# A change to a kernel

A Trainium2 kernel in raw Bass. Each change is traced through the code before it is run; then its result is given, and at the end why.

## The inputs

From the reference program:

~~~python
D_MODEL = 1024
BATCH = 1
SEQ = 256
DEPTH = 2
D_MIX = D_MODEL
HEAD_DIM = 64
A_HEADS = 4
A_WIDTH = A_HEADS * HEAD_DIM
A_CHUNK = 128
B_HEADS = 8
B_DK = 64
B_DV = 64
B_WIDTH = B_HEADS * B_DV
B_CONV = 4
B_CHUNK = 64
C_HEADS = 4
C_DK = 32
C_DV = 64
C_KEY = C_HEADS * C_DK
C_WIDTH = C_HEADS * C_DV
C_RANK = 16
C_TAU = 16.0
C_CHUNK = 64
D_FF = 2816
ALPHA = (2.0 * DEPTH) ** 0.25
BETA_INIT = (8.0 * DEPTH) ** -0.25
EPS = 1e-5
SPLITS = (A_WIDTH, A_WIDTH,
          3 * B_WIDTH, B_WIDTH, B_HEADS, B_HEADS,
          C_KEY, C_KEY, C_WIDTH, C_WIDTH, C_RANK)
D_IN = sum(SPLITS)
DEPTH_2 = 1
MIX_WIDTH = D_MODEL
A_WIDTH_2 = MIX_WIDTH // 2
B_WIDTH_2 = MIX_WIDTH - A_WIDTH_2
A_HEADS_2 = A_WIDTH_2 // HEAD_DIM
B_HEADS_2 = B_WIDTH_2 // (2 * HEAD_DIM)
DIL_PATTERNS = ((128, 1), (512, 4), (2048, 16))
BAND_BLOCK = 128
Q_BLOCK = 128
N_EXPERTS = 32
TOP_K = 4
D_FF_2 = D_MODEL
SWIGLU_LIMIT = 7.0
SWIGLU_ALPHA = 1.702
MOE_BLOCK = 128
RMS_EPS = 1e-6
def setup_inputs(seed=0):
    out = dict(first_inputs(seed))
    for name, value in second_inputs(seed + 1).items():
        if name != "x":
            out[name + "_2"] = value
    return out
def setup_inputs(seed=0):
    import zlib
    import numpy as np
    out = dict(_drawn_inputs(seed))
    spreads = {}
    factors = {'sgu_ln_g': 5.6,
     'sgu_ln_b': 8.0,
     'gla_gate_up': 2.705,
     'gla_gate_b': 5.015,
     'gla_norm_g': 2.787,
     'norm1_g_2': 3.433,
     'a_q_norm_g_2': 8.0,
     'a_k_norm_g_2': 8.0,
     'b_q_norm_g_2': 6.852,
     'b_k_norm_g_2': 6.672,
     'lambda_q1_2': 62.232,
     'lambda_k1_2': 200.0,
     'lambda_q2_2': 3.185,
     'diff_norm_g_2': 4.298,
     'b_router_2': 17.279,
     'b_gate_up_2': 38.856,
     'b_down_2': 48.944,
     'norm2_g_2': 2.814}
    for name, (base, spread) in spreads.items():
        noise = np.random.default_rng([zlib.crc32(name.encode()), seed]).standard_normal(out[name].shape)
        drawn = base * np.exp(spread * noise) if base else spread * noise
        out[name] = jnp.asarray(drawn.astype(out[name].dtype))
    for name, factor in factors.items():
        out[name] = (out[name] * factor).astype(out[name].dtype)
    return out
~~~

## The kernel

This version passes the check below. Parts that the changes do not touch are left out, as marked.

~~~python
import math
from contextlib import ExitStack
import concourse.bass as bass
from concourse import mybir
F32 = mybir.dt.float32
ALU = mybir.AluOpType
ACT = mybir.ActivationFunctionType
# ... lines 8 to 14 stand in the diff
PASSES = ((0, 0), (0, 1), (1, 0))
NEVER = -1e30
def ds1(i):
    return bass.ds(i, 1)
class Words:
    def __init__(self, memory, start, end):
        self.memory, self.at, self.end = memory, start, end
    def take(self, n):
        a = self.at
        self.at += n
        assert self.at <= self.end, (self.at, self.end)
        return self.memory[:, a:a + n]
    def rest(self):
        return Words(self.memory, self.at, self.end)
class Chain:
    def __init__(self, engine, sem):
        self.engine, self.sem, self.n = engine, sem, 0
# ... lines 32 to 49 left out
class Chip:
    def __init__(self, nc, D, T):
        self.nc, self.D, self.T = nc, D, T
        self.KD, self.NT = D // P, T // P
        self.words = 53120
        words = 1900 + (2 * self.NT + 2) * D + self.KD * T + RING * SLOT
        at = -(-nc.sbuf_base // 32) * 32
        self.memory = nc.alloc_sbuf_tensor("memory", [P, words], F32)
        self.rounded = nc.alloc_sbuf_tensor_at("memory_rounded", [P, words], F32R, offset=at)
        self.psum = nc.alloc_psum_tensor("banks", [P, 8, 512], F32)
# ... lines 60 to 64 left out
        self.later = w.take(P)
# ... lines 66 to 79 left out
        self.xT = w.take(self.KD * T).rearrange("p (k t) -> p k t", k=self.KD)
# ... lines 81 to 83 left out
        self.tmp = w.take(self.NT * D).rearrange("p (t d) -> p t d", t=self.NT)
# ... lines 85 to 90 left out
        self.once = semaphores(nc, "once", EXTRA)
    def slot(self, n):
        return n % RING
    def arrived(self, pe, n):
        pe.wait_ge(self.full[self.slot(n)], 16 * (n // RING + 1))
    def issue(self, sp, loads, lo, hi):
        for n in range(lo, min(hi, len(loads))):
            if n >= RING:
                sp.wait_ge(self.used, n - RING + 1)
            src = loads[n]
            dst = self.ring[:, self.slot(n), 0:src.shape[1] * src.shape[2]]
            sp.dma_start(dst.rearrange("p (a b) -> p a b", a=src.shape[1]), src)\
              .then_inc(self.full[self.slot(n)], 16)
def fill(chip, bank, n):
    for _ in range(n):
# ... lines 106 to 143 left out
    for tt in range(chip.NT):
# ... lines 145 to 149 left out
def post_norm(chip, s, gamma_beta, y_done, skip, eps, free_bank, between):
    nc, D = chip.nc, chip.D
    H = D // 2
    x, tmp, st, gbT = chip.x, chip.tmp, chip.stats, chip.gbT
# ... lines 154 to 158 left out
    def vector(dve, chain):
# ... lines 160 to 166 left out
        def variance(tt):
            a = 32 * tt
            nc.vector.bn_aggr(st[:, a + 12:a + 14], st[:, a:a + 12]).then_inc(s["variance"], 1)
# ... lines 170 to 176 left out
        def last_blocks(tt, lo=4, hi=8):
# ... lines 178 to 199 left out
        for tt in range(2):
# ... lines 201 to 238 left out
def ffn_phase(chip, s, spent, l, loads, base, F, FT, gamma_beta, skip, room, b_ada, rows_before, mod_before, on_gpsimd=None, columns=()):
    nc, D, KD, NT = chip.nc, chip.D, chip.KD, chip.NT
    STEPS, C = F // FT, FT // P
    gate, hidden = (chip.tmp[:, i, :].rearrange("p (t n) -> p t n", t=NT)[:, :, 0:FT] for i in range(2))
# ... lines 243 to 248 left out
    psum = chip.psum
# ... lines 250 to 262 left out
    first = range(2, 5)
# ... lines 264 to 276 left out
    with nc.Block() as block:
# ... lines 278 to 294 left out
        def _(pe):
            def gate_up_plain(tt):
                for q in range(2):
# ... lines 298 to 300 left out
                    rows = chip.ring[:, chip.slot(n), :].rearrange("p (k n) -> p k n", k=KD)
# ... lines 302 to 305 left out
            def gate_up(ft, tt):
# ... lines 307 to 310 left out
                for k in range(KD):
                    for xp, wp in PASSES:
                        rows = pairs[:, ft % 2, wp, :, :].rearrange("p q (k n) -> p q k n", k=KD)[:, :, k, :]
# ... lines 314 to 317 left out
            def turn(ft):
                pe.wait_ge(s["hidden"], NT * ft + NT)
                if ft >= 2:
                    pe.wait_ge(s["hidden_low"], ft - 1)
                for tt in range(NT):
                    for c in range(C):
                        j = tt * C + c
                        m = nc.tensor.transpose(psum[:, TURN + ft % 2, j * P:j * P + P],
                                                hidden[:, tt, c * P:c * P + P], chip.ident)
                m.then_inc(s["turned"], 1)
            def product(ft, tt, c, hp, wp, h):
                rows = down_rows[:, ft % 2, wp, :].rearrange("p (c n) -> p c n", c=C)
# ... lines 330 to 337 left out
            def down(ft):
                pe.wait_ge(s["hidden_low"], ft + 1)
                pe.wait_ge(chip.used, base + load_y(ft) + 1)
                last = ft == STEPS - 1
# ... lines 342 to 378 left out
        def _(act):
# ... lines 380 to 391 left out
            for ft in range(STEPS):
                silu(ft, 1)
                tiles = of_step(ft)
# ... lines 395 to 410 left out
        def _(dve):
# ... lines 412 to 425 left out
            def product(ft, tt):
# ... lines 427 to 438 left out
            for ft in range(STEPS):
                product(ft, 1)
                tiles = of_step(ft)
# ... lines 442 to 460 left out
def masks(chip, pool, chain):
    nc = chip.nc
    keep_where = nc.gpsimd.affine_select
    for m in (chip.chunk, chip.chunk_ones, chip.later):
        last = nc.gpsimd.memset(m, 1.0)
    chain(last)
    for m, cols in ((chip.chunk.rearrange("p (c n) -> p c n", c=2), 64), (chip.chunk_ones, P)):
        chain(keep_where(out=m, in_=m, compare_op=ALU.is_ge, fill=0.0, base=0,
                         pattern=[[-64, 2], [0, cols]], channel_multiplier=1))
        chain(keep_where(out=m, in_=m, compare_op=ALU.is_ge, fill=0.0, base=63,
                         pattern=[[64, 2], [0, cols]], channel_multiplier=-1))
    chain(nc.gpsimd.tensor_copy(chip.chunk_col, chip.chunk[:, 0:P:64]))
    chain(keep_where(out=chip.incl, in_=chip.chunk, compare_op=ALU.is_ge, fill=0.0, base=0,
                     pattern=[[1, P]], channel_multiplier=-1))
    chain(keep_where(out=chip.later, in_=chip.chunk, compare_op=ALU.is_gt, fill=0.0, base=0,
                     pattern=[[-1, P]], channel_multiplier=1))
# ... lines 477 to 491 left out
        chain(keep_where(out=m, in_=m, compare_op=ALU.is_ge, fill=0.0, base=0,
                         pattern=[[-2 * half, P // (2 * half)], [0, half]], channel_multiplier=1))
        chain(keep_where(out=m, in_=m, compare_op=ALU.is_ge, fill=0.0, base=half - 1,
                         pattern=[[2 * half, P // (2 * half)], [0, half]], channel_multiplier=-1))
# ... lines 496 to 498 left out
    chain(keep_where(out=m, in_=m, compare_op=ALU.is_ge, fill=0.0, base=0,
                     pattern=[[-32, 4], [0, 64]], channel_multiplier=1))
    chain(keep_where(out=m, in_=m, compare_op=ALU.is_ge, fill=0.0, base=31,
                     pattern=[[32, 4], [0, 64]], channel_multiplier=-1))
def constants(chip, s, x_in, c_in, loads):
    nc, NT = chip.nc, chip.NT
    c_rows = chip.norm_gb[0:8, 0, 0:P]
    with nc.Block() as block:
# ... lines 507 to 535 left out
        def block_of(tt, j):
            return (chip.xT[:, 4 * j:4 * j + 4, tt * P:tt * P + P],
                    chip.psum[:, 2 * tt + j, :].rearrange("p (k n) -> p k n", k=4))
# ... lines 539 to 554 left out
A_W, B_W, C_K, C_V = 256, 512, 128, 256
QKV0, Z0, M0, D_IN = 512, 2048, 2560, 3360
MT = (D_IN - M0) // 2
WIN_TILES = [("tokens", M0, MT), ("tokens", M0 + MT, MT),
# ... lines 559 to 562 left out
H_A, H_Z, H_M = 0, 512, 1024
H_COL = {M0: H_M, M0 + MT: H_M + MT, 0: H_A, Z0: H_Z}
BETA, DECAY, CQ, CK, CV, CR, CG = (H_M + v for v in (0, 8, 16, 144, 272, 528, 784))
# ... lines 566 to 576 left out
    for _, c0, n in WIN_TILES:
# ... lines 578 to 581 left out
def mix_phase(chip, s, spent, l, loads, base, par, gamma_beta, skip, room, rows_before, mod_before):
    nc, D, KD, NT = chip.nc, chip.D, chip.KD, chip.NT
    psum, ident = chip.psum, chip.ident
# ... lines 585 to 620 left out
    S = w.take(512).rearrange("p (b g v) -> p b g v", b=2, g=4)
# ... lines 622 to 627 left out
    rows, parT = w.take(P), w.take(52)
    bpar, gnorm = take3(2, 8), take3(2, 64)
    gate_up, gate_b, glowT = w.take(P), w.take(P), take3(NT, P)
    sp, spa, lg = take3(NT, 136), take3(NT, 136), take3(NT, 136)
# ... lines 632 to 646 left out
    with nc.Block() as block:
# ... lines 648 to 664 left out
        def _(pool):
# ... lines 666 to 687 left out
            for tt in range(NT):
                gate = h[:, tt, H_Z:H_Z + 512].rearrange("p (h v) -> p h v", h=8)
                nc.gpsimd.tensor_tensor(gate, gate, each_block(gnorm[:, 0, :], 8), ALU.mult).then_inc(s["gate_z"], 1)
        @block.tensor
        def _(pe):
            mm = nc.tensor.matmul
            def unit(n, k0=0, k1=KD):
                t, half = divmod(n, 2)
                kind, c0, cols = WIN_TILES[t]
# ... lines 697 to 746 left out
            def cumulate():
                pe.wait_ge(s["lg"], 1)
                for tt in range(NT):
                    bank = psum[:, 7 - tt, :]
# ... lines 751 to 985 left out
        def _(act):
            copy, func = nc.scalar.copy, nc.scalar.activation
            def evac(n):
                t, half = divmod(n, 2)
                kind, c0, cols = WIN_TILES[t]
# ... lines 991 to 1112 left out
        def _(dve):
# ... lines 1114 to 1173 left out
            def squares(tt):
# ... lines 1175 to 1177 left out
            def gated(tt):
# ... lines 1179 to 1182 left out
                gate = h[:, tt, H_Z:H_Z + 512].rearrange("p (g o v) -> p o g v", g=4, o=2)
                tt_op(gate, gate, split_heads(ob[:, tt, :, :]), ALU.mult).then_inc(s["b_out"], 1)
            def spatial_norm():
                dve.wait_ge(s["sgu_dev"], 1)
                for tt in range(NT):
                    v, st = h[:, tt, A_W:2 * A_W], sgst[:, tt, :]
# ... lines 1189 to 1273 left out
            for tt in range(NT):
# ... lines 1275 to 1277 left out
                gate = h[:, tt, CR:CR + 256].rearrange("p (h v) -> p h v", h=4)
# ... lines 1279 to 1368 left out
        self.acc = w.take(chip.NT * chip.D).rearrange("p (t d) -> p t d", t=chip.NT)
WIDE = 3 * P
N_OUT = 4
UNITS = 24
STEPS = 4
ALL = 2 * STEPS
def gate_up_pair(w_gate_up, e, j):
    return w_gate_up[0:1, ds1(e), 2 * j * P:2 * j * P + 2 * P, :].rearrange("a e (p c) n -> (a e p) (c n)", p=P)
def gate_up_rows(w_gate_up, e, k):
    j, c = divmod(k, 2)
    return gate_up_pair(w_gate_up, e, j)[:, c * SLOT:c * SLOT + SLOT]
def down_quad(w_down, e, j):
    return w_down[0:1, ds1(e), 4 * j * P:4 * j * P + 4 * P, :].rearrange("a e (p c) n -> (a e p) (c n)", p=P)
# ... lines 1382 to 1390 stand in the diff
def attend_loads(chip, w_in, w_out):
    project = [w_in[0:1, half * 4 * P:(half + 1) * 4 * P, t * 512:(t + 1) * 512]
               .rearrange("a (k p) n -> p (a k) n", p=P) for t in range(6) for half in range(2)]
    output = [w_out[0:1, 2 * P * i:2 * P * i + 2 * P, :].rearrange("a (k p) n -> p (a k) n", p=P)
              for i in range(N_OUT)]
    return project, output
SPLIT_WORDS = 4 * SLOT
PARTS_WORDS = SPLIT_WORDS + 2 * SLOT
class AttendRoom:
    def __init__(self, chip, parts, later, words, routed):
# ... lines 1401 to 1403 left out
        self.gate1 = self.b_down = chip.norm_gb[:, 0, :]
        w = Words(words, 0, words.shape[1])
        take3 = lambda a, b: w.take(a * b).rearrange("p (a b) -> p a b", a=a)
        self.proj = take3(chip.NT, 3072)
        self.gatesT = w.take(chip.T)
        at = w.at
# ... lines 1410 to 1415 left out
        last = words[:, at + 2 * SLOT:at + 3 * SLOT]
# ... lines 1417 to 1422 left out
        self.st, self.hst = w.take(32), w.take(192)
        self.wr = take3(8, NE)
        self.br, self.cst = w.take(NE), w.take(NE)
        self.ones, self.before = w.take(P), w.take(P)
        self.gains = w.take(4)
# ... lines 1428 to 1435 stand in the diff
PIECES = ((0, P), (P, WIDE))
def attend_phase(chip, s, spent, routed, room, par, loads, base, n_project, b_down, mod_row, w_gate_up, b_gate_up, w_down, rows_before):
    nc, D, KD, NT = chip.nc, chip.D, chip.KD, chip.NT
    psum, ident = chip.psum, chip.ident
    (norm1, a_q, a_k, b_q, b_k, lq1, lk1, lq2, lk2, diff_g, norm2, w_router, b_router) = par
    proj, st, hst, lam4 = room.proj, room.st, room.hst, room.lam4
# ... lines 1442 to 1447 left out
    squares = chip.tmp.rearrange("p t (k n) -> p (t k) n", k=4)
    halves = [slice(64 * c, 64 * c + 64) for c in range(2)]
# ... lines 1450 to 1455 left out
    o_ss = lambda i: hst[:, 168 + 2 * i:170 + 2 * i]
# ... lines 1457 to 1460 left out
    o_rows = lambda n: proj[:, :, 1536 * (n // STEPS) + P * (n % STEPS):][:, :, 0:P]
    with nc.Block() as block:
        @block.sync
        def _(sp):
# ... lines 1465 to 1480 left out
            for dst, src in small:
                sp.dma_start(dst, src).then_inc(s["small"], 16)
            for dst, src in thin:
                sp.dma_start(dst, src, allow_slow_non_contiguous=True).then_inc(s["small"], 16)
            chip.issue(sp, loads, base + RING, base + RING + 4)
            sp.wait_ge(s["x_final"], NT)
            sp.dma_start(room.gate1, mod_row[0:1, 2 * D:3 * D].to_broadcast([P, D])).then_inc(s["gate1"], 16)
            for r in range(0, P, NE):
                sp.dma_start(bias_raw[r:r + NE, :].rearrange("e (g n) -> e g n", g=2),
                             b_gate_up[0:1, :, :].rearrange("a e (g h n) -> (a e) h g n", g=2, h=2)[:, (r // NE) % 2, :, :])\
# ... lines 1491 to 1515 stand in the diff
            sel = nc.gpsimd.affine_select
            pool.sem_clear(spent)
            nc.gpsimd.iota(room.distance[:, 0:P], pattern=[[-1, P]], base=0, channel_multiplier=1)
# ... lines 1519 to 1547 left out
        def _(pe):
# ... lines 1549 to 1559 left out
            def unit(u):
# ... lines 1561 to 1564 left out
                first = True
                for j in range(2):
# ... lines 1567 to 1569 left out
                    for tt in range(NT):
                        for xp, wp in PASSES:
                            rows = split[:, u % 4, wp, :].rearrange("p (k n) -> p k n", k=2)
# ... lines 1573 to 1576 left out
                            first = False
                m.then_inc(s["split_used"], 1)
            def turn_heads(n):
# ... lines 1580 to 1582 left out
                bank = (4, 6, 0, 2)[n]
# ... lines 1584 to 1587 left out
            def score(n):
# ... lines 1589 to 1594 left out
                if n == 5:
                    pe.wait_ge(s["mixT"], 1)
# ... lines 1597 to 1602 left out
            def turn_w(n):
                if n < STEPS:
                    pe.wait_ge(s["exp"], n + 1)
                else:
                    pe.wait_ge(s["w"], n - STEPS + 1)
# ... lines 1608 to 1611 left out
            def pv(n):
# ... lines 1613 to 1622 left out
                m.then_inc(s["pv"], 1)
            def turn_a():
                pe.wait_ge(s["o"], STEPS)
# ... lines 1626 to 1628 left out
                m.then_inc(s["mix_turned"], 1)
            def turn_b(i):
                pe.wait_ge(s["d_out"], i + 1)
                pe.wait_ge(s["scored"], STEPS + 3 + i % 2)
                if i >= 2:
                    pe.wait_ge(s["mixT"], i)
                for tt in range(NT):
                    m = nc.tensor.transpose(psum[:, pair(STEPS + i) + 1, tt * P:tt * P + P], o_rows(STEPS + i)[:, tt, :], ident)
                m.then_inc(s["mix_turned"], 1)
            def output(k, tts=(0, 1), parts=(0, 1)):
                n = OUT + k // 2
                if tts[0] == 0 or parts == (0,):
                    chip.arrived(pe, n)
                    pe.wait_ge(s["mixT"], 1 if k < STEPS else k - STEPS + 2)
# ... lines 1643 to 1716 left out
            def turn_x(tt, h):
                pe.wait_ge(s["x_new"], 1 if tt == 0 else 2 + h)
# ... lines 1719 to 1737 left out
            logits(1, 1).then_inc(s["r_mm"], 1)
# ... lines 1739 to 1751 left out
        def _(act):
# ... lines 1753 to 1760 left out
            def x_lead(k):
                act.wait_ge(s["ht"], k + 1)
                func(x_parts[:, 0, k, :], chip.xT[:, k, :], ACT.Identity, bias=shift1T[:, k:k + 1]).then_inc(s["x_lead"], 1)
            def evac(t):
                act.wait_ge(s["split_used"], 4 * t + 4)
                bank = 2 * (t % 2)
                copy(proj[:, :, 512 * t:512 * t + 512], psum[:, bank:bank + 2, :]).then_inc(s["evac"], 1)
            def square_heads(n):
                act.wait_ge(s["evac"], (1, 2, 4, 5)[n])
                if n >= 2:
                    act.wait_ge(s["h_ss"], n - 1)
                func(head_squares(n), heads(n), ACT.Square).then_inc(s["sq_heads"], 1)
            def rms_heads(n):
                act.wait_ge(s["h_ss"], n + 1)
                func(head_rms(n), head_ss(n), ACT.Sqrt, bias=chip.eps[:, 2:3], scale=1 / HD).then_inc(s["h_rms"], 1)
            def take_keys(kind):
                act.wait_ge(s["heads_turned"], 2 * kind + 2)
                bank = (6, 2)[kind]
                copy(kT[kind].rearrange("p g (t n) -> p t g n", t=NT),
                     psum[:, bank:bank + 2, :].rearrange("p t (g n) -> p t g n", g=4)).then_inc(s["k_T"], 1)
            def exps(n):
                act.wait_ge(s["t_max"], n + 1)
                for c in range(2):
                    for tt, (a, b) in enumerate(PIECES):
                        i = 2 * c + tt
                        part = t_buf[:, n % 2, c, a:b]
                        m = func(part, part, ACT.Exp, scale=ATT_SCALE, bias=peak(n)[:, i:i + 1],
                                 accum_out=sums(n)[:, i:i + 1])
                m.then_inc(s["exp"], 1)
            def take_w(n):
                act.wait_ge(s["w_turned"], n + 1)
                if n >= 2:
                    act.wait_ge(s["pv"], n - 1)
                src = psum[:, pair(n):pair(n) + (2 if n < STEPS else 1), 0:WIDE]
                copy(wT[:, n % 2, 0:src.shape[1], :], src).then_inc(s["wT"], 1)
            def take_a():
                act.wait_ge(s["mix_turned"], 1)
                copy(chip.xT[:, 0:4, :].rearrange("p k (t n) -> p t k n", t=NT),
                     psum[:, 4:6, :].rearrange("p t (k n) -> p t k n", k=4)).then_inc(s["mixT"], 1)
            def take_b(i):
                act.wait_ge(s["mix_turned"], i + 2)
                copy(chip.xT[:, STEPS + i, :], psum[:, pair(STEPS + i) + 1, 0:chip.T]).then_inc(s["mixT"], 1)
# ... lines 1803 to 1809 stand in the diff
                func(o_rms(i), o_ss(i), ACT.Sqrt, bias=chip.eps[:, 2:3], scale=1 / P).then_inc(s["d_rms"], 1)
            func(squares[:, 0:4, :], chip.xT[:, 0:4, :], ACT.Square).then_inc(s["sq_act"], 1)
            lead(0)
            lead(1)
# ... lines 1814 to 1836 left out
            func(st[:, 20:22], st[:, 22:24], ACT.Exp).then_inc(s["lam_e"], 1)
# ... lines 1838 to 1865 left out
            copy(chip.bias_table[halves[0], :], bias_raw[halves[0], :]).then_inc(s["bias_lead"], 1)
            act.wait_ge(s["bias_lead"], 1)
            copy(chip.bias_low[halves[1], :], bias_raw[halves[1], :]).then_inc(s["bias_lead"], 1)
# ... lines 1869 to 1891 left out
            def first_blocks(tt):
                act.wait_ge(s["x_turned"], 2 * tt + 1)
                for k in range(4):
                    m = func(chip.xT[:, k, tt * P:tt * P + P], psum[:, 4 + 2 * tt, k * P:k * P + P], ACT.Identity,
                             scale=gain2T[:, k:k + 1])
# ... lines 1897 to 1903 stand in the diff
            square(1)
            act.wait_ge(s["n_ss"], 2)
            func(st[:, 2:4], st[:, 0:2], ACT.Sqrt, bias=chip.eps[:, 2:3], scale=1 / D).then_inc(s["n_rms"], 1)
            act.wait_ge(s["rank"], 1)
            for tt in range(NT):
                m = func(routed.gates[:, tt, :], room.logit[:, tt, 0:NE], ACT.Exp, bias=st[:, 10 + tt:11 + tt])
# ... lines 1910 to 1913 left out
        def _(dve):
# ... lines 1915 to 1940 left out
            def small_ones():
                dve.wait_ge(s["small"], 16 * SMALL)
                chain(tt_op(lam4[:, 0:4:2, :], lam4[:, 0:4:2, :], lam4[:, 1:4:2, :], ALU.mult))
                red(st[:, 22:24], lam4[:, 0:4:2, :], AX, ALU.add).then_inc(s["lam"], 1)
# ... lines 1945 to 1962 left out
            def sum_heads(n):
                dve.wait_ge(s["sq_heads"], n + 1)
                red(head_ss(n).rearrange("p (t h) -> p t h", t=NT),
                    head_squares(n).rearrange("p t (h d) -> p t h d", d=HD), AX, ALU.add).then_inc(s["h_ss"], 1)
# ... lines 1967 to 1974 left out
            def take_queries(kind):
                dve.wait_ge(s["heads_turned"], 2 * kind + 1)
                bank = (4, 0)[kind]
# ... lines 1978 to 2009 left out
            def take_o(n):
                dve.wait_ge(s["pv"], n + 1)
                if n < STEPS:
                    chain(recip(sums(n), sums(n)))
                    for tt in range(NT):
                        src = psum[:, pair(n), 0:2 * P].rearrange("p (c t d) -> p c t d", c=2, t=NT)[:, :, tt, :]
# ... lines 2016 to 2028 left out
            tt_op(squares[:, 4:8, :], chip.xT[:, 4:8, :], chip.xT[:, 4:8, :], ALU.mult).then_inc(s["sq_dve"], 1)
# ... lines 2030 to 2117 left out
            norm_o(3)
            dve.wait_ge(s["bias_lead"], 2)
            tt_op(chip.bias_table[halves[1], :], bias_raw[halves[1], :], chip.bias_low[halves[1], :].bitcast(F32), ALU.subtract)
            dve.wait_ge(s["gate1"], 16)
# ... lines 2122 to 2129 stand in the diff
            def last_blocks(tt):
                dve.wait_ge(s["x_turned"], 2 * tt + 2)
                for k in range(4, 8):
                    m = ts(chip.xT[:, k, tt * P:tt * P + P], psum[:, 5 + 2 * tt, (k - 4) * P:(k - 3) * P],
# ... lines 2134 to 2141 left out
            dve.wait_ge(s["r_mm"], 1)
# ... lines 2143 to 2164 left out
CAP = 64
ACC, GATE_BANK, UP_BANK, Y_BANK, SHARED_BANK = 0, 4, 5, 6, 7
EXPERTS = ("gates tables_turned gatesT down_rows xe_low chain picked gu_read g_ready sig gated hidden sel back back_turned back_out gathered rows_out rows_turned xe "
           "turned act ye scat last_half down_bias tables scat_first first_rows last_rows")
def reach(eng, sem, value):
    if not isinstance(value, int) or value > 0:
        eng.wait_ge(sem, value)
def first_experts_loads(w_gate_up):
    return [gate_up_rows(w_gate_up, 0, k).unsqueeze(1) for k in range(RING)]
D_EXPERT = 1024
HALF = D_EXPERT // 2
EXPERT_WORDS = 2 * CAP + 256 + 256 + 3 * HALF + 2 * 8 * CAP + HALF + 3
LATE_WORDS = 2048 + 256 + 256 + 1 + 4 * 1024 + 256 + NE + 1 + 6 * SLOT + 2 * P
class ExpertRoom:
    def __init__(self, chip, words, attend):
        self.double, self.more, self.once = attend.double, attend.more, attend.once
        w = Words(words, 0, EXPERT_WORDS)
        take3 = lambda a, b: w.take(a * b).rearrange("p (a b) -> p a b", a=a)
        self.bias = chip.bias_table.rearrange("p (g n) -> p g n", g=2)
        self.pick, self.halves, self.rows = chip.bias_pick, chip.bias_halves, chip.bias_rows
        self.sel = take3(chip.NT, CAP)
        self.back = take3(chip.NT, P)
        self.scatterT = take3(chip.NT, P)
        self.gate, self.up, self.sig = (w.take(HALF) for _ in range(3))
        self.xeT, self.actT = take3(8, CAP), take3(8, CAP)
        self.ye = self.xe = w.take(HALF)
class LateRoom:
    def __init__(self, chip, words):
        w = Words(words, 0, words.shape[1])
        self.bias_row, self.bias = w.take(2048), chip.norm_gb.rearrange("p s d -> p (s d)")
        self.sel = w.take(256).rearrange("p (t n) -> p t n", t=2)
        self.idle = w.take(1)
        self.sig = w.take(1024)
        self.gate, self.up, self.ye = (w.take(1024) for _ in range(3))
        self.selT = w.take(256).rearrange("p (t n) -> p t n", t=2)
        self.rows_of_e = w.take(256).rearrange("p (t n) -> p t n", t=2)
        self.places = w.take(2 * P).rearrange("p (a n) -> p a n", a=2)
        self.xeT, self.actT = chip.xT[:, :, 0:P], chip.xT[:, :, P:2 * P]
        rest = w.take(6 * SLOT).rearrange("p (s n) -> p s n", s=6)
        self.rows = [chip.ring[:, i, :] for i in range(6)] + [rest[:, i, :] for i in range(6)]
# ... lines 2205 to 2211 stand in the diff
def experts_phase(chip, s, spent, base, routed, room, gatesT, b_down_rows, b_down, w_gate_up, b_gate_up, w_down, out):
    nc, D, KD, NT = chip.nc, chip.D, chip.KD, chip.NT
    psum, ident = chip.psum, chip.ident
    G8, D4 = KD, KD // 2
    LAST = NE - 1
    first_turn = lambda e: isinstance(e, int) and e == 0
    outside = lambda e: isinstance(e, int) and e == -1
    CYCLE = 2 * RING
    assert LOADS == CYCLE and CYCLE - G8 == D4
    def number(e, j):
# ... lines 2222 to 2235 stand in the diff
    def slot(e, j):
        i = once(e, j)
        if i is not None:
            return room.once[i]
        p = in_cycle(e, j)[0]
        return chip.ring[:, chip.slot(base + p), :] if p < RING else room.more[p - RING]
    def full(e, j):
        i = once(e, j)
        if i is not None:
            return chip.once[i]
        p = in_cycle(e, j)[0]
        return chip.full[chip.slot(base + p)] if p < RING else chip.more[p - RING]
    def filled(e, j):
        if once(e, j) is not None:
            return 16
        p, turn, beyond = in_cycle(e, j)
        first = 16 * ((base + p) // RING + 1) if p < RING else 16
# ... lines 2253 to 2257 left out
    def both(e, j):
# ... lines 2259 to 2261 left out
        i = chip.slot(base + p)
# ... lines 2263 to 2267 left out
            return full(e, j), 16 * ((base + p) // RING + alone_so_far) if p < RING else 16 * alone_so_far
        if alone(e, j):
            return full(e, j), filled(e, j)
        return full(e, j - j % 2), filled(e, j - j % 2)
# ... lines 2272 to 2281 stand in the diff
        return room.xeT if isinstance(e, int) and e == LAST else room.actT
    halves = [slice(CAP * h, CAP * h + CAP) for h in range(2)]
    with nc.Block() as block:
        @block.sync
        def _(sp):
            down_rows = lambda e, k: down_pair(w_down, e, k)
            def load(e, j, src):
                if not isinstance(e, int) or number(e, j) >= CYCLE:
                    sp.wait_ge(chip.used, emptied(e, j))
                sp.dma_start(slot(e, j), src).then_inc(full(e, j), 16)
            def load_both(e, j, src):
                sp.wait_ge(chip.used, emptied(e, j + 1))
                sp.dma_start(both(e, j), src).then_inc(full(e, j), 16)
            def turn(e):
                if isinstance(e, int) and e == LAST:
                    for k in range(G8):
                        load(LAST, k, gate_up_rows(w_gate_up, LAST, k))
                    for k in range(D4):
                        load(LAST, G8 + k, down_rows(LAST - 1, k))
                    return
# ... lines 2302 to 2325 stand in the diff
                load(NE, k, down_rows(LAST, k))
            sp.wait_ge(chip.used, emptied(NE, D4 - 1))
            for c, sem in enumerate((full(NE, D4 - 1), s["last_half"])):
                part = slice(c * D_EXPERT, c * D_EXPERT + D_EXPERT)
                sp.dma_start(slot(NE, D4 - 1)[:, part], down_rows(LAST, D4 - 1)[:, part]).then_inc(sem, 16)
# ... lines 2331 to 2338 left out
        def _(pe):
            mm = nc.tensor.matmul
            def gate_up(e, tiles, between=None, later=None):
                pe.wait_ge(s["xe"], e + 1)
# ... lines 2343 to 2350 left out
                for k in tiles:
                    pe.wait_ge(*landed(e, k))
                    rows = slot(e, k)
                    for bank, c0 in ((GATE_BANK, 0), (UP_BANK, D_EXPERT)):
                        for h in range(2):
                            m = mm(psum[halves[h], bank, :], rows_in(e)[:, k, :],
                                   rows[:, c0 + h * HALF:c0 + h * HALF + HALF], start=False, stop=True,
# ... lines 2358 to 2361 left out
                    if k == 5 and later:
                        later()
            def down(e, j0, tiles=range(D4), bank=Y_BANK):
                if tiles[0] == 0:
                    pe.wait_ge(s["act"], e)
# ... lines 2367 to 2380 stand in the diff
                return isinstance(e, int) and e == NE and i == D4 - 1
            def turn_back(e):
                pe.wait_ge(s["back"], e)
                pe.wait_ge(s["act"], e)
# ... lines 2385 to 2394 left out
            def turn_rows(e):
# ... lines 2396 to 2399 left out
                for c in range(4):
                    bank = Y_BANK if outside(e) and c >= 2 else SHARED_BANK
# ... lines 2402 to 2414 left out
            def turn_hidden(e):
                pe.wait_ge(s["hidden"], e + 1)
                if isinstance(e, int) and e == LAST:
                    pe.wait_ge(s["back_out"], LAST)
                else:
                    pe.wait_ge(s["xe"], e + 2)
# ... lines 2421 to 2424 left out
            def scatter(e):
                pe.wait_ge(s["ye"], e)
# ... lines 2427 to 2441 left out
            def turn(e):
                gate_up(e, range(AHEAD if isinstance(e, int) and e == 1 else 0, G8), lambda: middle(e))
                turn_rows(e)
                down(e, G8)
                turn_hidden(e)
                scatter(e)
# ... lines 2448 to 2450 left out
            add_x(chip, 1, 0)
            gate_up(0, range(G8), lambda: middle(0), lambda: turn_rows(0))
            add_x(chip, 1, 1)
            fill(chip, Y_BANK, 1)
# ... lines 2455 to 2470 stand in the diff
            turn_hidden(LAST)
            down(LAST, G8, (2, 3))
            down(NE, 0, (0,), GATE_BANK)
            scatter(LAST)
# ... lines 2475 to 2478 left out
        def _(act):
# ... lines 2480 to 2491 left out
            def take_gathered(e):
# ... lines 2493 to 2498 left out
                m.then_inc(s["xe"], 1)
            def sigmoid(e):
                act.wait_ge(s["g_ready"], e + 1)
                nc.scalar.activation(room.sig, room.gate, ACT.Sigmoid, scale=1.702).then_inc(s["sig"], 1)
# ... lines 2503 to 2523 left out
            copy(routed.acc[:, 0, 0:512], psum[:, 0, :]).then_inc(s["first_rows"], 1)
            act.wait_ge(s["scat"], NE)
            copy(routed.acc[:, 1, 0:512], psum[:, 2, :]).then_inc(s["last_rows"], 1)
        @block.vector
        def _(dve):
# ... lines 2529 to 2543 left out
            def weights_of_tokens():
                chain = Chain(dve, s["chain"])
                st = chip.stats
# ... lines 2547 to 2549 left out
                tt_op(routed.gates, routed.gates, each_col(st[:, 40:42], NE), ALU.mult).then_inc(s["gates"], 1)
# ... lines 2551 to 2560 left out
            def pick(e):
                ts(room.pick, room.halves, room.rows[:, ds1(e)], None, ALU.mult).then_inc(s["picked"], 1)
            def activate(e):
                dve.wait_ge(chip.used, taken(e, G8))
                reach(dve, s["turned"], e)
                ts(room.gate, psum[:, GATE_BANK, :], 7.0, None, ALU.min).then_inc(s["g_ready"], 1)
                ts(room.up, psum[:, UP_BANK, :], 7.0, -7.0, ALU.min, ALU.max).then_inc(s["gu_read"], 1)
# ... lines 2568 to 2570 left out
                dve.wait_ge(s["sig"], e + 1)
                tt_op(room.gate, room.gate, room.sig, ALU.mult).then_inc(s["gated"], 1)
# ... lines 2573 to 2576 left out
            def take_down(e, done, bank=Y_BANK):
                dve.wait_ge(chip.used, done)
                reach(dve, s["scat"], e - 1)
                tt_op(room.ye, psum[:, bank, :], gate2, ALU.mult).then_inc(s["ye"], 1)
# ... lines 2581 to 2606 left out
            nc.vector.tensor_copy(routed.acc[:, 0, 512:1024], psum[:, 1, :]).then_inc(s["first_rows"], 1)
            dve.wait_ge(s["scat"], NE)
            nc.vector.tensor_copy(routed.acc[:, 1, 512:1024], psum[:, 3, :]).then_inc(s["last_rows"], 1)
LATE = ("chain l_gate l_added l_stored l_sel l_gathered l_xeT l_bias_row l_bias l_rows l_gu l_summed l_capped l_sig l_gated l_hidden l_turned "
        "l_actT l_down l_ye l_selT l_scat")
def late_round(chip, s, routed, room, w_gate_up, b_gate_up, w_down, e, half, gate2_row, out):
    nc, D, KD, NT = chip.nc, chip.D, chip.KD, chip.NT
    psum, ident, rows = chip.psum, chip.ident, room.rows
    flat = lambda b, n: psum[:, b:b + n, :].rearrange("p b n -> p (b n)")
    columns = lambda x, k: x.rearrange("p (j n c) -> p j c n", j=KD // 2, c=2)[:, k // 2, k % 2, :]
    with nc.Block() as block:
# ... lines 2618 to 2695 left out
        def _(dve):
# ... lines 2697 to 2719 left out
            for tt in range(NT):
                acc = routed.acc[:, tt, :]
# ... lines 2722 to 2738 left out
def second_half(chip, s_attend, s_first, s_late, routed, par, loads, base, n_project, mod_row, w_gate_up, b_gate_up, w_down, b_down, out, rows_before):
    nc = chip.nc
    with nc.sbuf_tensor("attend_words", [P, ATTEND_WORDS], F32) as words:
        with nc.sbuf_tensor("attend_parts", [P, PARTS_WORDS], F32R) as parts:
            pass
        with nc.sbuf_tensor("attend_later", [P, PARTS_WORDS], F32) as later:
# ... lines 2745 to 2748 left out
    with nc.sbuf_tensor("late_room", [P, LATE_WORDS], F32) as words:
        late_experts(chip, s_late, routed, LateRoom(chip, words), w_gate_up, b_gate_up, w_down, mod_row[0:1, 5 * chip.D:6 * chip.D], out)
FFN_STEP = 256
WIDE_SET, SLIM_SET = 100, 30
# ... lines 2753 to 2757 left out
def build(nc, a, out):
    DEPTH, D, F = a["ffn1_w1"].shape
    T = a["x"].shape[1]
    alpha = (2.0 * DEPTH) ** 0.25
    chip = Chip(nc, D, T)
    wide, slim = semaphores(nc, "wide", WIDE_SET), semaphores(nc, "slim", SLIM_SET)
# ... lines 2764 to 2768 left out
    loads, base = [], []
# ... lines 2770 to 2779 left out
    for l in range(DEPTH):
        def ffn(i, on_gpsimd=None, columns=()):
# ... lines 2782 to 2786 left out
            with nc.sbuf_tensor(f"ffn_room_{l}_{i}", [P, chip.words - chip.fixed], F32R) as room:
# ... lines 2788 to 2792 left out
        with nc.sbuf_tensor(f"mix_room_{l}", [P, chip.words - chip.fixed], F32) as room:
# ... lines 2794 to 2820 left out
~~~

## The check

Each version is built for the chip and then run in the instruction-level simulator with its race detector on. The run must end, and the outputs must be finite and agree with the reference within bounds. A version can fail by a data race, a semaphore race, a deadlock, NaN or inf, wrong values, a read of memory that it has not written, or a refusal by the build. The simulator fills memory that was never written with NaN and refuses most reads of bytes that still belong to an earlier tile.

## Change 1, to the kernel above

~~~diff
--- before.py
+++ after.py
@@ -8,7 +8,8 @@
 AX = mybir.AxisListType.X
 P = 128
 RING = 6
-EXTRA, APART = 8, 18
+GROUPS = ((8, 4), (13, 2), (18, 4))
+EXTRA = sum(n for _, n in GROUPS)
 SLOT = 2048
 F32R = mybir.dt.float32r
 MOD_BANK = 7
@@ -1382,9 +1383,13 @@
 def down_pair(w_down, e, k):
     j, c = divmod(k, 2)
     return down_quad(w_down, e, j)[:, c * SLOT:c * SLOT + SLOT]
-FREE_EARLY = 7
-def once_rows(w_gate_up, w_down, i):
-    return down_pair(w_down, APART - 1, i) if i < 4 else gate_up_rows(w_gate_up, APART + 1, i - 4)
+FREE_EARLY = 9
+def load_once(chip, sp, room, w_down, i):
+    e, k = [(e, k) for e, n in GROUPS for k in range(n)][i]
+    dst, src = room.once[i], down_pair(w_down, e - 1, k).rearrange("p (c n) -> p c n", c=2)
+    if len(dst.shape) == 4:
+        src = src.rearrange("p c (h n) -> p c h n", h=2)
+    sp.dma_start(dst, src).then_inc(chip.once[i], 16)
 def add_x(chip, tt, h):
     chip.nc.tensor.matmul(chip.psum[:, ACC + 2 * tt + h, :], chip.ident, chip.x[:, tt, h * 512:h * 512 + 512], start=True, stop=True,
                           skip_group_check=True)
@@ -1428,8 +1433,13 @@
         self.mod2T = take3(3, chip.KD)
         self.logit, self.marked = take3(chip.NT, NE + TOP), take3(chip.NT, NE + TOP)
         acc = routed.acc.rearrange("p t d -> p (t d)")
-        self.once = [later[:, 0:SLOT], later[:, SLOT:2 * SLOT], last, acc, words[:, 2 * SLOT:3 * SLOT],
-                     *(v.rearrange("p a b -> p (a b)") for v in (chip.tmp, chip.xT)), words[:, at + 3 * SLOT:at + 4 * SLOT]]
+        in_two = lambda v: v.rearrange("p (c n) -> p c n", c=2)
+        self.product = self.proj[:, :, 2048:3072]
+        first_kind = self.proj[:, :, 512:1536]
+        o_columns = self.proj.rearrange("p t (k n) -> p t k n", k=2)[:, :, :, 0:512]
+        self.once = [in_two(later[:, 0:SLOT]), in_two(later[:, SLOT:2 * SLOT]), first_kind, chip.tmp, in_two(last), in_two(acc),
+                     o_columns, self.product, in_two(chip.xT.rearrange("p k t -> p (k t)")),
+                     in_two(words[:, at + 3 * SLOT:at + 4 * SLOT])]
         self.t_buf = acc[:, 0:4 * WIDE].rearrange("p (b c n) -> p b c n", b=2, c=2)
         self.rows_rms = acc[:, 4 * WIDE:4 * WIDE + chip.T]
 ATTEND_WORDS = 6144 + 256 + SLOT + 3 * WIDE + 4 * WIDE + 2048 + 4 * HD + P + 32 + 192 + 8 * NE + 2 * NE + 2 * P + 4 + 24 + 10 * NE - 2 * NE + 4 * TOP
@@ -1491,25 +1501,29 @@
                     .then_inc(s["bias"], 16)
             chip.issue(sp, loads, base + RING + 4, OUT + RING)
             sp.wait_ge(s["split_used"], UNITS)
-            once = lambda i: sp.dma_start(room.once[i], once_rows(w_gate_up, w_down, i)).then_inc(chip.once[i], 16)
+            once = lambda i: load_once(chip, sp, room, w_down, i)
             for m in range(RING, 2 * RING - 1):
                 dst = room.more[m - RING]
                 sp.dma_start(dst, gate_up_rows(w_gate_up, *divmod(m, KD))).then_inc(chip.more[m - RING], 16)
             once(0)
             once(1)
+            sp.wait_ge(s["pv"], STEPS)
+            once(2)
+            sp.wait_ge(s["h_ss"], 4)
+            once(3)
             chip.issue(sp, loads, OUT + RING, OUT + RING + 2)
             sp.wait_ge(s["pv"], ALL)
             sp.dma_start(room.more[RING - 1], gate_up_rows(w_gate_up, *divmod(2 * RING - 1, KD))).then_inc(chip.more[RING - 1], 16)
-            once(2)
-            once(3)
+            once(4)
+            once(5)
             chip.issue(sp, loads, OUT + RING + 2, OUT + RING + 3)
-            sp.wait_ge(s["mixT"], 1 + STEPS)
-            once(4)
+            sp.wait_ge(s["mix_turned"], 1 + STEPS)
+            once(6)
             chip.issue(sp, loads, OUT + RING + 3, OUT + RING + N_OUT)
             sp.wait_ge(s["n_ss"], NT)
-            once(5)
+            once(7)
             sp.wait_ge(s["r_mm"], 1)
-            once(6)
+            once(8)
         @block.gpsimd
         def _(pool):
             chain = Chain(pool, s["pchain"])
@@ -1803,7 +1817,7 @@
             def o_squares(i):
                 act.wait_ge(s["o"], STEPS + i + 1)
                 for tt in range(NT):
-                    m = func(squares[:, tt, 0:P], o_rows(STEPS + i)[:, tt, :], ACT.Square, accum_out=o_ss(i)[:, tt:tt + 1])
+                    m = func(room.product[:, tt, 0:P], o_rows(STEPS + i)[:, tt, :], ACT.Square, accum_out=o_ss(i)[:, tt:tt + 1])
                 m.then_inc(s["d_ss"], 1)
             def o_deviation(i):
                 act.wait_ge(s["d_ss"], i + 1)
@@ -1897,7 +1911,7 @@
                 m.then_inc(s["hT_first"], 1)
             def square(tt):
                 act.wait_ge(s["x_new"], 1 + 2 * tt)
-                func(chip.tmp[:, tt, :], chip.x[:, tt, :], ACT.Square, accum_out=st[:, tt:tt + 1]).then_inc(s["n_ss"], 1)
+                func(room.product[:, tt, :], chip.x[:, tt, :], ACT.Square, accum_out=st[:, tt:tt + 1]).then_inc(s["n_ss"], 1)
             square(0)
             first_blocks(0)
             first_blocks(1)
@@ -2122,8 +2136,8 @@
             def new_x(tt, cols, *mixed):
                 dve.wait_ge(*mixed)
                 both = psum[:, 2 * tt:2 * tt + 2, :].rearrange("p b n -> p (b n)")
-                chain(tt_op(chip.tmp[:, tt, cols], room.gate1[:, cols], both[:, cols], ALU.mult))
-                tt_op(chip.x[:, tt, cols], chip.x[:, tt, cols], chip.tmp[:, tt, cols], ALU.add).then_inc(s["x_new"], 1)
+                chain(tt_op(room.product[:, tt, cols], room.gate1[:, cols], both[:, cols], ALU.mult))
+                tt_op(chip.x[:, tt, cols], chip.x[:, tt, cols], room.product[:, tt, cols], ALU.add).then_inc(s["x_new"], 1)
             new_x(0, slice(0, D), s["mixed"], 1)
             new_x(1, slice(0, D // 2), s["mixed"], 2)
             new_x(1, slice(D // 2, D), chip.used, OUT + N_OUT)
@@ -2205,7 +2219,7 @@
 def store(chip, sp, routed, out, tt, done):
     sp.dma_start(out[0:1, tt * P:tt * P + P, :].rearrange("b p d -> (b p) d"), routed.acc[:, tt, :]).then_inc(done, 16)
 AHEAD = 2
-QUIET = 12
+QUIET = 23
 class Passed:
     def __init__(self):
         self.tiles = 0
@@ -2222,14 +2236,19 @@
         return j if first_turn(e) else G8 + LOADS * (e - 1) + j
     def taken(e, j):
         return base + j if first_turn(e) else e * LOADS + (base + j - D4)
-    apart = number(APART, G8)
+    groups = [(number(e, G8), tiles) for e, tiles in GROUPS]
     passed = Passed()
+    def passed_at(n):
+        return sum(tiles for start, tiles in groups if n >= start + tiles)
     def once(e, j):
-        return number(e, j) - apart if isinstance(e, int) and apart <= number(e, j) < apart + EXTRA else None
+        for start, tiles in groups:
+            if isinstance(e, int) and start <= number(e, j) < start + tiles:
+                return passed_at(start) + number(e, j) - start
+        return None
     def in_cycle(e, j):
         if isinstance(e, int):
             n = number(e, j)
-            turn, p = divmod(n if n < apart else n - EXTRA, CYCLE)
+            turn, p = divmod(n - passed_at(n), CYCLE)
             return p, 0, turn
         beyond, p = divmod(G8 + j - passed.tiles, CYCLE)
         return p, e, beyond - 1
@@ -2272,10 +2291,18 @@
     def emptied(e, j):
         if not isinstance(e, int):
             return taken(e, j - CYCLE + 1)
-        n = number(e, j) - CYCLE
-        if n + CYCLE >= apart:
-            n -= EXTRA
-        return base + (n if n < apart else n + EXTRA) + 1
+        n = number(e, j)
+        n -= passed_at(n) + CYCLE
+        for start, tiles in groups:
+            if n >= start:
+                n += tiles
+        return base + n + 1
+    def block_of(tile, c, h):
+        if len(tile.shape) == 4:
+            return tile[:, c, h, :]
+        if len(tile.shape) == 3:
+            return tile[:, c, h * HALF:h * HALF + HALF]
+        return tile[:, c * D_EXPERT + h * HALF:c * D_EXPERT + h * HALF + HALF]
     def rows_in(e):
         return room.actT if first_turn(e) else room.xeT
     def act_rows(e):
@@ -2302,24 +2329,25 @@
                 if not isinstance(e, int):
                     j0 = 0
                 else:
-                    j0 = D4 // 2 if e == 1 else (EXTRA - D4) // 2 if e == APART + 1 else 0
+                    j0 = D4 // 2 if e == 1 else 0
                 for j in range(j0, G8 // 2):
                     load_both(e, 2 * j, gate_up_pair(w_gate_up, e, j))
-                if isinstance(e, int) and e == APART:
-                    return
-                load_both(e, G8, down_quad(w_down, e - 1, 0))
-                load_both(e, G8 + 2, down_quad(w_down, e - 1, 1))
+                for j in range(2):
+                    if once(e, G8 + 2 * j) is None:
+                        load_both(e, G8 + 2 * j, down_quad(w_down, e - 1, j))
             sp.dma_start(b_down_rows[0:NE, :], b_down[0:1, :, :].rearrange("a e n -> (a e) n")).then_inc(s["down_rows"], 16)
             for i in range(FREE_EARLY, EXTRA):
-                sp.dma_start(room.once[i], once_rows(w_gate_up, w_down, i)).then_inc(chip.once[i], 16)
+                load_once(chip, sp, room, w_down, i)
             turn(1)
-            passed.tiles = 0
-            with sp.Fori(2, APART) as e:
-                turn(e)
-            for e in range(APART, APART + 3):
-                turn(e)
-            passed.tiles = EXTRA
-            with sp.Fori(APART + 3, LAST) as e:
+            passed.tiles, first = 0, 2
+            for group, tiles in GROUPS:
+                with sp.Fori(first, group) as e:
+                    turn(e)
+                turn(group)
+                turn(group + 1)
+                passed.tiles += tiles
+                first = group + 2
+            with sp.Fori(first, LAST) as e:
                 turn(e)
             turn(LAST)
             for k in range(D4 - 1):
@@ -2367,14 +2395,13 @@
                     reach(pe, s["ye"], e - 1 if bank == Y_BANK else 0)
                 for i in tiles:
                     pe.wait_ge(*landed(e, j0 + i))
-                    rows = slot(e, j0 + i)
+                    tile = slot(e, j0 + i)
                     for c in range(2):
                         k = 2 * i + c
                         if in_halves(e, i) and c == 1:
                             pe.wait_ge(s["last_half"], 16)
                         for h in range(2):
-                            m = mm(psum[halves[h], bank, :], act_rows(e - 1)[:, k, :],
-                                   rows[:, c * D_EXPERT + h * HALF:c * D_EXPERT + h * HALF + HALF],
+                            m = mm(psum[halves[h], bank, :], act_rows(e - 1)[:, k, :], block_of(tile, c, h),
                                    start=(k == 0), stop=(k == KD - 1))
                     m.then_inc(chip.used, 1)
             def in_halves(e, i):
@@ -2455,16 +2482,17 @@
             gate_up(1, range(AHEAD))
             turn_hidden(0)
             turn(1)
-            passed.tiles = 0
-            with pe.Fori(2, QUIET) as e:
+            passed.tiles, first = 0, 2
+            for group, tiles in GROUPS:
+                with pe.Fori(first, group) as e:
+                    turn(e)
+                turn(group)
+                passed.tiles += tiles
+                first = group + 1
+            with pe.Fori(first, QUIET) as e:
                 turn(e)
             add_bias()
-            with pe.Fori(QUIET, APART) as e:
-                turn(e)
-            for e in range(APART, APART + 2):
-                turn(e)
-            passed.tiles = EXTRA
-            with pe.Fori(APART + 2, LAST) as e:
+            with pe.Fori(QUIET, LAST) as e:
                 turn(e)
             gate_up(LAST, range(G8), lambda: turn_back(LAST))
             down(LAST, G8, (0, 1))
~~~

### Trace

1. The hunks, in order.
 - `GROUPS`, `EXTRA` = 10: once-only tiles fall in three groups instead of one, and semaphores "once" go from 8 to 10.
 - `FREE_EARLY` = 9, `load_once`: every once tile is now a down pair, shaped p c n or p c h n.
 - `AttendRoom.once`: ten destinations; three (`first_kind`, `o_columns`, `product`) cover all of `proj`.
 - The attend sync queue: waits pv, h_ss, mix_turned, n_ss, r_mm before once(2..8).
 - `o_squares`, `square`, `new_x`: scratch moves from `chip.tmp` to `room.product`.
 - `QUIET` 12 → 23: `add_bias` moves later.
 - `passed_at`, `once`, `in_cycle`, `emptied`, `block_of`: numbering and tile views.
 - The sync loops, `down`, and the PE loops follow the groups.

2. Numbering. With G8 = 8, LOADS = 12, D4 = 4, number(e,8) = 12e+4, so the groups start at 100, 160 and 220. once gives 0..3, 4..5, 6..9. `load_once` lists (8,0..3), (13,0..1), (18,0..3) and takes `down_pair(w_down, e - 1, k)`. Index and source agree.

3. Does the cycle still fit after an odd-sized shift?
 - e=10, j=0: number 116. Static `emptied`: 116-4-12 = 100, lifted to 104, plus 1 = 105. Dynamic `taken(e, j - CYCLE + 1)` = 116-11 = 105. Equal.
 - e=14: 164-6-12 = 146, lifted to 150, so 151. Leaving out the group of two, the previous tile of that slot is 164-14 = 150. Right.
 - e=15: 158 goes to 162, then 164, so 165; dynamic 176-11 = 165.
 - e=20 with ten passed: divmod(8-10, 12) gives p=10, turn e-2; static 12e-14 gives the same.
 All shifts are even, so pairs do not straddle p=5/6. The bodies of `alone` and most of `both` are left out, but every printed count closes.

4. Loops. Sync: turn(1), 2..7, 8, 9, 10..12, 13, 14, 15..17, 18, 19, 20..30, LAST. PE: 2..7, 8, 9..12, 13, 14..17, 18, 19..22, bias, 23..30. Each expert occurs once. At e=13 `once(13, 8)` is set and `once(13, 10)` is None, so only the second quad is loaded by `load_both`; the first is once 4 and 5. Closed.

5. Shapes. `first_kind`, `chip.tmp` and `product` are [128,2,1024]. `o_columns` splits 3072 into 2×1536 and takes 512: [128,2,2,512], and `src` is split with h=2. `block_of` returns 512 columns in each case. Partition stays in dim 0. Legal.

6. Is `proj` dead when the DMAs write it?
 - once(2), columns 512:1536 (first kind's keys and values), waits pv 4. The Trainium skill's TensorE page states that matmuls start and complete in program order, and pv counts them; key turns precede the scores. Closed.
 - once(6), columns 0:512 and 1536:2048, waits mix_turned 5: `turn_a` plus four `turn_b`, the PE readers of `o_rows`. Closed.
 - once(7), columns 2048:3072, waits n_ss 2, raised by `square`, the last printed writer.

7. Is `product` free for `o_squares`? It writes columns 2048:2176, second-kind keys, after o ≥ 5, hence after those keys were turned and scored. Values start at 2560. `new_x` writes everything after `mixed`, which follows mixT and all pv. `square(tt)` waits x_new 1 + 2·tt, and x_new is raised by the add that reads `product`. Closed.

8. Does the sync queue deadlock? pv 4 and h_ss 4 do not need the loads `OUT + RING` onwards; those loads wait on used ≥ OUT+1, reached in `output`, which waits mixT, itself after the first four pv. No printed cycle. Other users of `chip.tmp` after h_ss 4 may stand in left-out lines; none is shown.

9. Who else owns those words once experts run? `ExpertRoom` takes `Words(words, 0, EXPERT_WORDS)`: sel 128, back 256, scatterT 256, gate/up/sig 1536, xeT/actT 1024, ye 512, total 3712. Its call is left out, so the place has to come from a space count.
 - Fixed memory: 1900 + 6144 + 2048 + 12288 = 22380 words.
 - `ATTEND_WORDS` = 14668; `PARTS_WORDS` = 12288; `routed.acc` alone 2048.
 - Sum 51384 of `self.words = 53120`: 1736 words left. A separate 3712-word room does not fit.

10. Can it fit inside words and later? Before the change these 26956 words held six `more` tiles (12288), five once tiles (later twice, `last`, `words[:, 2 * SLOT:3 * SLOT]`, at+3·SLOT: 10240), gatesT (256) and the room (3712): 26496. It fits, and the free hole is words 0:4096, below the old tile at 4096:6144.
 After the change seven once tiles live there (14336): 14336 + 12288 + 256 + 3712 = 30592, above 26956 and above 28692 with the spare words. The fixed part offers nothing: x and norm_gb are in use, the ring is in use, tmp and xT are already once tiles. The one assumption is that the `more` tiles also lie in words and later; nothing printed gives another home. The gain of two tiles is exactly the 4096 words of that hole.

11. What meets there? `proj` starts at word 0, row tt at 3072·tt. If the room starts at word 0, as `Words(words, 0, EXPERT_WORDS)` has it for the attend words:
 - once(2) writes words 512:1536: scatterT 384:640, gate 640:1152 and up 1152:1664.
 - once(6) writes 0:512, 1536:2048 and 3072:3584: sel, back, part of scatterT, up, sig, actT and ye.
 - once(7) writes 2048:3072: sig, xeT and actT.
 In experts the DVE writes `room.gate` by `ts(room.gate, psum[:, GATE_BANK, :], ...)` in `activate(0)`. The matching DMA signals `chip.once[2]`; its visible consumer is PE at e=8, through `landed`. No printed wait on `chip.once[2]` comes before the DVE write of e=0. The Trainium skill's DMA page gives only the completion semaphore as the order. once(6) and once(7) stand the same way towards sel, xeT and actT. Even in a lucky order the weights for experts 7 and 17 are overwritten by activations before they are read.

12. Does a barrier between the phases save it? An engine barrier does not wait for the landing of these SP DMAs, and the old code itself lets once tiles cross the phase with waits only at use. The line that would close it is not printed.

13. Weighing. Numbering, shapes, waits in attend and scratch moves close. The remaining fault is that `proj`'s low 4096 words, the only room the count leaves for `ExpertRoom`, now hold staged weights. The first meeting is a write by the compute engines early in experts against a DMA write on which they have not waited, so a data race is expected before wrong values. The doubt is the unprinted `ExpertRoom` call.

Verdict before the run: it fails with a data race (chance of passing: 33 in 100).

### Result

The version failed with a data race.

~~~text
RaceCondition: Single-core race (core 0)
WRITE(attend_words) without proper synchronization with prior op WRITE(attend_words) that updates once6 to 16, but this WRITE only waited on once6 >= 0. The prior op is SDMA packets on HWDGE queue of SP (qSPDynamicHW) engines 0,1,2,3,4,5,6,7,8,9,10,11,12,13,14,15 (#319 on engine 0).
Prior Instruction I-9857 :  SP DMACopy wait:S[wide45]>=5 out=[dt.float32@attend_words_set:[[14668, 128], [1536, 4], [1, 512]]] in=[dt.float32@in_w_down_2_set+17825792:[[4096, 128], [512, 4], [1, 512]]] queue=qSPDynamicHW mode=Copy oob_is_err=True cce_op=AluOpType.bypass single_packet=False ant_dge_precooked=True  update:S[once6]+=16
Current Instruction I-12771 : DVE TensorScalarPtr out=[dt.float32@attend_words_set:[[14668, 128], [1, 64]]] in=[dt.float32@kept_set+318:[[3522, 128], [1, 64]], dt.float32@kept_set+130:[[3522, 128], [1, 1]], dt.float32@kept_set+196:[[3522, 128], [1, 1]]] op0=AluOpType.is_equal reverse0=False op1=AluOpType.mult reverse1=False apply_transpose=False is_tensor_scalar_addr=False is_scalar_tensor_tensor=False is_tensor_tensor_scan=False negate_second_output=False 
~~~

## Trying a fix

Step 11 found this fault. The first writer is the SP DMA of `once(6)`, with its four 512-column pieces at pitch 1536 in `attend_words`. The second is the DVE write of 64 columns at word 0, `sel`, with no wait on `once6`. `ExpertRoom` needs words 0:3712, leaving space for one proj tile, 4096:6144.

~~~diff
--- before.py
+++ after.py
@@ -9,5 +9,5 @@
 P = 128
 RING = 6
-GROUPS = ((8, 4), (13, 2), (18, 4))
+GROUPS = ((8, 4), (13, 2), (18, 2))
 EXTRA = sum(n for _, n in GROUPS)
 SLOT = 2048
@@ -1384,5 +1384,5 @@
     j, c = divmod(k, 2)
     return down_quad(w_down, e, j)[:, c * SLOT:c * SLOT + SLOT]
-FREE_EARLY = 9
+FREE_EARLY = 7
 def load_once(chip, sp, room, w_down, i):
     e, k = [(e, k) for e, n in GROUPS for k in range(n)][i]
@@ -1436,8 +1436,6 @@
         in_two = lambda v: v.rearrange("p (c n) -> p c n", c=2)
         self.product = self.proj[:, :, 2048:3072]
-        first_kind = self.proj[:, :, 512:1536]
-        o_columns = self.proj.rearrange("p t (k n) -> p t k n", k=2)[:, :, :, 0:512]
-        self.once = [in_two(later[:, 0:SLOT]), in_two(later[:, SLOT:2 * SLOT]), first_kind, chip.tmp, in_two(last), in_two(acc),
-                     o_columns, self.product, in_two(chip.xT.rearrange("p k t -> p (k t)")),
+        self.once = [in_two(later[:, 0:SLOT]), in_two(later[:, SLOT:2 * SLOT]), chip.tmp, in_two(last), in_two(acc),
+                     in_two(words[:, 2 * SLOT:3 * SLOT]), in_two(chip.xT.rearrange("p k t -> p (k t)")),
                      in_two(words[:, at + 3 * SLOT:at + 4 * SLOT])]
         self.t_buf = acc[:, 0:4 * WIDE].rearrange("p (b c n) -> p b c n", b=2, c=2)
@@ -1509,20 +1507,18 @@
             once(1)
             sp.wait_ge(s["pv"], STEPS)
+            sp.wait_ge(s["h_ss"], 4)
             once(2)
-            sp.wait_ge(s["h_ss"], 4)
-            once(3)
             chip.issue(sp, loads, OUT + RING, OUT + RING + 2)
             sp.wait_ge(s["pv"], ALL)
             sp.dma_start(room.more[RING - 1], gate_up_rows(w_gate_up, *divmod(2 * RING - 1, KD))).then_inc(chip.more[RING - 1], 16)
+            once(3)
             once(4)
-            once(5)
             chip.issue(sp, loads, OUT + RING + 2, OUT + RING + 3)
             sp.wait_ge(s["mix_turned"], 1 + STEPS)
-            once(6)
             chip.issue(sp, loads, OUT + RING + 3, OUT + RING + N_OUT)
             sp.wait_ge(s["n_ss"], NT)
-            once(7)
+            once(5)
             sp.wait_ge(s["r_mm"], 1)
-            once(8)
+            once(6)
         @block.gpsimd
         def _(pool):
~~~

No staged tile then touches words 0:3712, and the tile at 4096:6144 is loaded after every wait that guarded its words before. Eight tiles remain in three groups, all shifts are even, and the total shift of eight equals that of the passing version, so `LAST` keeps its slots. The risks are a use of `chip.tmp` or a count in `alone` and `both` in left-out lines, hidden so far behind this race. These weigh less than the cure. Chance of passing: 84 in 100.

The patched version passed the check.

The pass confirms that with `first_kind`, `o_columns` and `product` gone from `once` the race is gone in the simulator; the patched version was not run on a chip. It cures the fault and keeps three groups, but gives up two of the ten once tiles, the second down quad at 18, now loaded by `load_both`. The total is back at the eight of the version before the change, so the two extra tiles that the change sought are not won. The 4-D branches in `load_once` and `block_of` are left unused.

## Why change 1 failed

Two writes to the same bytes need an order, and the Trainium skill's DMA page gives it for a DMA only at the full completion increment. Before the change the one tile staged in `proj`, `words[:, 2 * SLOT:3 * SLOT]`, lay above the room. A chip would be harmed in any order: `sel` and expert 17's down weights, not consumed until `turn(18)`, share bytes, so late data would spoil `sel`, and early data would be overwritten before use.

The trace in hindsight. Steps 9 to 11 decided it: the count left the room of 3712 words no other place than `proj`'s low words. That rested on the left-out `ExpertRoom` call, which the run bears out.

Step 11 works out `room.gate` against `chip.once[2]` and names `sel` only after it, yet `sel` was the first to meet a staged tile. Its line for once(2) leaves out that tile's second block, 3584:4608, which covers the last 128 words of `ye`. Its line for once(6) leaves out a fourth block, 4608:5120, and its line for once(7) a second one, 5120:6144; both lie beyond the room.

The patched version passed with shifts of 4, 6 and 8; the shift of 10 was not reached by a passing run.

To carry over. When a change parks long-lived DMA data in a buffer thought dead, list every later room carved from the same words, by start and length, and check that each is disjoint from the data, or is used only before the DMA is issued or after the last read of the data, with waits that enforce this. A wait on the DMA's semaphore alone orders the two writes but does not keep the data until it is read.
